# A change to a kernel

A Trainium2 kernel in raw Bass. Each change is traced through the code before it is run; then its result is given, and at the end why.

## The inputs

From the reference program:

~~~python
D_MODEL = 1024
BATCH = 1
SEQ = 256
DEPTH = 2
GRID_W = 64
CTX_LEN = 256
N_MIXERS = 3
N_MOD = 6
EPS = 1e-6
S5_GROUP = 16
S5_GROUPS = D_MODEL // S5_GROUP
S5_STATE = 64
N_DIRS = 2
DT_MIN = 1e-3
DT_MAX = 1e-1
POOL_WINDOWS = (2, 4, 8, 16)
POOL_GROUPS = len(POOL_WINDOWS)
POOL_WIDTH = D_MODEL // POOL_GROUPS
FNET_GROUPS = 4
FNET_WIDTH = D_MODEL // FNET_GROUPS
D_FF = 2816
N_EXPERTS = 8
TOP_K = 2
D_FF_EXPERT = 3584
N_S5_LAYERS = (DEPTH - 1) // N_MIXERS + 1
N_POOL_LAYERS = (DEPTH - 2) // N_MIXERS + 1
N_FNET_LAYERS = (DEPTH - 3) // N_MIXERS + 1
N_DENSE_LAYERS = (DEPTH + 1) // 2
N_MOE_LAYERS = DEPTH // 2
kernel_name = "hybrid_s5_pool_fourier_moe_dit"
~~~

The reference program's inputs, by name, type and shape:

~~~text
x: float32 [1, 256, 1024]
c: float32 [1, 1024]
ctx: float32 [1, 256, 1024]
c_ctx: float32 [1024]
ada_w: float32 [2, 1024, 6144]
ada_b: float32 [2, 6144]
norm_mix: float32 [2, 1024]
norm_ffn: float32 [2, 1024]
norm_final: float32 [1024]
s5_lambda_re: float32 [1, 2, 64, 64]
s5_lambda_im: float32 [1, 2, 64, 64]
s5_log_step: float32 [1, 2, 64]
s5_b_re: float32 [1, 2, 64, 64, 16]
s5_b_im: float32 [1, 2, 64, 64, 16]
s5_c_re: float32 [1, 2, 64, 16, 64]
s5_c_im: float32 [1, 2, 64, 16, 64]
s5_d: float32 [1, 1024]
s5_glu_w: float32 [1, 1024, 1024]
s5_glu_b: float32 [1, 1024]
pool_w: float32 [1, 4, 256, 256]
pool_b: float32 [1, 1024]
pool_scale: float32 [1, 1024]
fnet_w: float32 [0, 1024, 1024]
fnet_b: float32 [0, 1024]
ffn_w_gate: float32 [1, 1024, 2816]
ffn_w_up: float32 [1, 1024, 2816]
ffn_w_down: float32 [1, 2816, 1024]
moe_router: float32 [1, 1024, 8]
moe_w_gate: float32 [1, 8, 1024, 3584]
moe_w_up: float32 [1, 8, 1024, 3584]
moe_w_down: float32 [1, 8, 3584, 1024]
~~~

## The kernel

This version passes the check below. Parts that the changes do not touch are left out, as marked.

~~~python
import concourse.bass as bass
from concourse import mybir
from contextlib import ExitStack
P = 128
D = 1024
SEQ = 256
TT = SEQ // P
KT = D // P
GROUPS, GW, NST = 64, 16, 64
CH = 8
NCH = SEQ // CH
HG = GROUPS // 2
BG = 8
NMOD = 6
DFF = 2816
FC0 = 256
NF0 = DFF // FC0
NE = 8
DFE = 3584
FC1 = 512
NF1 = DFE // FC1
NSLOT = 7
SLOT = 2048
NPIECE = 6
PIECE = 1024
NADA = 3
EPS = 1e-6
SQ = 6
ORD = 7
def build(nc, x_in, ctx_in, cond_in, ada_w, ada_b, norm_mix, norm_ffn, norm_final,
# ... lines 31 to 34 left out
    ALU, ACT, AX = mybir.AluOpType, mybir.ActivationFunctionType, mybir.AxisListType
    MUL, ADD, SUB = ALU.mult, ALU.add, ALU.subtract
    mod_d = nc.dram_tensor("mod_scratch", (2, 2, NMOD * D), F32).ap()
    u_d = nc.dram_tensor("u_scratch", (GROUPS, GW, CH, 2 * NCH), F32).ap()
    t_d = nc.dram_tensor("kernel_scratch", (GROUPS, GW, 240), F32).ap()
    z_d = nc.dram_tensor("z_scratch", (SEQ, D), F32).ap()
    ctx = ExitStack()
    with ctx:
        mem = ctx.enter_context(nc.sbuf_tensor("common_mem", [P, 2560 + P], F32))
        sems = {}
        def S(name):
            if name not in sems:
                sems[name] = ctx.enter_context(nc.semaphore(name))
            return sems[name]
        def at(o, *dims, of=None):
            n = 1
            for d in dims:
                n *= d
            v = (of or mem)[:, o:o + n]
            if len(dims) == 1:
                return v
            names = "abcd"[:len(dims)]
            return v.rearrange(f"p ({' '.join(names)}) -> p {' '.join(names)}", **{k: d for k, d in zip(names, dims)})
        ident, tri, ones, iota = (at(i * P, P) for i in range(4))
        hlat = at(512, TT, D)
        flag_i = ctx.enter_context(nc.sbuf_tensor("flag", [P, 8], I32))
        small = at(2560, P)
        TOTAL = 52980 - 2560 - P
        with nc.sbuf_tensor("s5_mem", [P, TOTAL], F32) as s5_mem:
# ... lines 64 to 66 left out
        def take(*dims):
            n = 1
            for d in dims:
                n *= d
            o[0] += n
            return at(o[0] - n, *dims, of=era[0])
# ... lines 73 to 82 left out
        tmp = at(U_off, 32, GROUPS, of=s5_mem)
        M_off = o[0]
        M_sb = take(2, BG, P)
        S_rhs = take(2, HG, NCH)
        ut = at(M_off, 2, TT, D, of=s5_mem)
        P_re = take(BG, CH, GW)
        P_im = take(BG, CH, GW)
        C_sb = take(2, GROUPS, GW)
        Bp_sb = take(2, GROUPS, GW)
        Bb_sb = take(2, GROUPS + 1, GW)
        pw = take(4, GROUPS, CH)
        T_sb = take(4, 2, 240)
        DU_off = o[0]
        y_in = take(BG, CH, GW)
        y_sb = take(CH, BG * GW)
        stage = at(DU_off, 4, 512, of=s5_mem)
        N_off = o[0]
        tmpP = take(BG, CH, GW)
        tmpG = take(BG, CH, GW)
        Npow = at(N_off, CH + 1, 2, GROUPS, of=s5_mem)
        LT = take(2, 2, GROUPS)
        sc4 = take(2, 2, HG)
        sc2 = take(2, HG)
        D_sb = take(GROUPS // 4)
        DD = take(GROUPS // 4, GW)
# ... lines 108 to 112 left out
        LATE = 18000
        late_mem = ctx.enter_context(nc.sbuf_tensor("late_mem", [P, LATE], F32))
# ... lines 115 to 134 left out
        with nc.sbuf_tensor("before_glu", [P, TOTAL - LATE - KT * D], F32), nc.sbuf_tensor("glu_sb", [P, KT, D], F32) as glu_sb:
            pass
        F32R = mybir.dt.float32r
        def parts(name, *dims):
            return ctx.enter_context(nc.sbuf_tensor(name, [P, *dims], F32R))
        x_hi, x_lo = parts("x_hi", KT, SEQ), parts("x_lo", KT, SEQ)
        h_hi, h_lo = parts("h_hi", 4, P), parts("h_lo", 4, P)
        ring = ctx.enter_context(nc.sbuf_tensor("weight_ring", [P, NSLOT, SLOT], F32))
        w_hi, w_lo = parts("w_hi", NPIECE, PIECE), parts("w_lo", NPIECE, PIECE)
        bank = [ctx.enter_context(nc.psum_tensor(f"bank{i}", [P, 512], F32)) for i in range(8)]
        def psum(i, *dims):
            v = bank[i][:, :]
            names = "abcd"[:len(dims)]
            return v.rearrange(f"p ({' '.join(names)}) -> p {' '.join(names)}", **{k: d for k, d in zip(names, dims)})
# ... lines 149 to 151 left out
        ADA_UNITS = 2 * 3 * KT
        FFN_UNITS = 3 * NF0
        FFN_PIECES = 2 * FFN_UNITS
        FFN_LOADS = [len(range(s, FFN_UNITS, 6)) for s in range(6)] + [0]
        ORDER = []
# ... lines 157 to 161 left out
        EXPERT_UNITS, EXPERT_PIECES = len(ORDER), 2 * len(ORDER)
        assert EXPERT_UNITS % NSLOT == 0 and EXPERT_PIECES % NPIECE == 0 and FFN_PIECES % NPIECE == 0
        def ffn_pieces(kind, c):
            if kind == "down":
                return FFN_PIECES if isinstance(c, int) and c == NF0 - 1 else 6 * c + 10
            if isinstance(c, int) and c == 0:
                return {"gate": 2, "up": 4}[kind]
            return 6 * c + {"gate": 0, "up": 2}[kind]
        def expert_pieces(i, kind, c):
            return i * EXPERT_PIECES + (FFN_PIECES + 2 * (ORDER.index((kind, c, 1)) + 1))
        @block.sync
        def _(sp):
# ... lines 174 to 191 left out
            sp.dma_start(glu_sb[:, 2:KT], glu_v[:, 2:KT]).then_inc(S("glu_in"), 16)
            sp.wait_ge(S("mod_out"), 6 * 64)
            sp.wait_ge(S("y_done"), 2)
            sp.dma_start(glu_sb[:, 0:2], glu_v[:, 0:2]).then_inc(S("glu_in"), 16)
# ... lines 196 to 202 left out
            def ffn_load(kind, c, m, before):
                s = m % 6
                if before is not None:
                    sp.wait_ge(S("low"), before)
                if kind == "down":
                    dst = ring[:, s].rearrange("p (f n) -> p f n", f=2)
                    src = w_down[bass.ds(c * FC0, FC0), :].rearrange("(f p) n -> p f n", p=P)
                else:
                    dst = ring[:, s].rearrange("p (k n) -> p k n", k=KT)
                    src = (gate_v if kind == "gate" else up_v)[:, :, bass.ds(c * FC0, FC0)]
                sp.dma_start(dst, src).then_inc(full[s], 16)
            ffn_load("gate", 0, 0, None)
            ffn_load("up", 0, 1, None)
# ... lines 216 to 224 left out
            def expert_loads(i, e):
                for r, (kind, c, half) in enumerate(ORDER):
# ... lines 227 to 238 left out
                    else:
                        src = gates[kind][bass.ds(e, 1), half * 512:(half + 1) * 512, cols].rearrange("o (k p) n -> p (o k) n", p=P)
                        dst = ring[:, s].rearrange("p (k n) -> p k n", k=4)
                    sp.dma_start(dst, src).then_inc(full[s], 16)
            expert_loads(0, 0)
            with sp.Fori(1, NE) as i:
# ... lines 245 to 247 left out
            with sp.If(more):
                with sp.Fori(NE, 2 * NE) as i:
                    expert_loads(i, i - NE)
        @block.gpsimd
        def _(pool):
            def g_table(b):
                g0, q = b * BG, b % 4
                G = slice(g0, g0 + BG)
                Cr, Ci = (C_sb[:, j, G].unsqueeze(2).to_broadcast([P, BG, CH, GW]) for j in range(2))
                W = [pw[:, j, G].unsqueeze(3).to_broadcast([P, BG, CH, GW]) for j in range(4)]
                if b >= 4:
                    pool.wait_ge(S("y_done"), 1)
                gr, gi = (t[:, q * BG:(q + 1) * BG] for t in (G_re, G_nim))
                k = 6 * b
                nc.gpsimd.tensor_tensor(gr, Cr, W[0], MUL).then_inc(S("g_chain"), 1)
                nc.gpsimd.tensor_tensor(tmpG, Ci, W[2], MUL).then_inc(S("g_chain"), 1)
                pool.wait_ge(S("g_chain"), k + 2)
                nc.gpsimd.tensor_tensor(gr, gr, tmpG, ADD).then_inc(S("g_chain"), 1)
                nc.gpsimd.tensor_tensor(gi, Cr, W[2], MUL).then_inc(S("g_chain"), 1)
                pool.wait_ge(S("g_chain"), k + 4)
                nc.gpsimd.tensor_tensor(tmpG, Ci, W[3], MUL).then_inc(S("g_chain"), 1)
                pool.wait_ge(S("g_chain"), k + 5)
                nc.gpsimd.tensor_tensor(gi, gi, tmpG, ADD).then_inc(S("g_chain"), 1)
                pool.wait_ge(S("g_chain"), k + 6)
            pool.wait_ge(S("pw_ready"), 1)
            pool.wait_ge(S("c_in"), 32)
            for b in range(4):
                g_table(b)
            for b in (4, 5):
                Br, Bi = (Bp_sb[:, j, b * BG:(b + 1) * BG].unsqueeze(2).to_broadcast([P, BG, CH, GW]) for j in range(2))
                W = [pw[:, j, b * BG:(b + 1) * BG].unsqueeze(3).to_broadcast([P, BG, CH, GW]) for j in range(4)]
                pool.wait_ge(S("pt_done"), 4 * b)
                k = 5 * (b - 4)
                nc.gpsimd.tensor_tensor(P_re, Br, W[0], MUL).then_inc(S("p_chain"), 1)
                nc.gpsimd.tensor_tensor(tmpG, Bi, W[2], MUL).then_inc(S("p_chain"), 1)
                pool.wait_ge(S("p_chain"), k + 2)
                nc.gpsimd.tensor_tensor(P_re, P_re, tmpG, ADD).then_inc(S("p_chain"), 1)
                nc.gpsimd.tensor_tensor(P_im, Br, W[1], MUL).then_inc(S("p_chain"), 1)
                pool.wait_ge(S("p_chain"), k + 4)
                nc.gpsimd.tensor_tensor(tmpG, Bi, W[0], MUL).then_inc(S("p_chain"), 1)
                pool.wait_ge(S("p_chain"), k + 5)
                nc.gpsimd.tensor_tensor(P_im, P_im, tmpG, ADD).then_inc(S("P_ready"), 1)
                pool.wait_ge(S("P_ready"), b + 1)
            for b in (4, 5):
                g_table(b)
        @block.scalar
        def _(act):
            def copy(dst, src, name, n=1):
                nc.scalar.activation(dst, src, ACT.Copy).then_inc(S(name), n)
            act.wait_ge(S("cond_in"), 16)
            nc.scalar.activation(cs[:, 1], cs[:, 0], ACT.Silu).then_inc(S("cond_silu"), 1)
            act.wait_ge(S("lam_in"), 48)
            nc.scalar.activation(tmp[:, 3], tmp[:, 2], ACT.Exp).then_inc(S("step_exp"), 1)
            def squares(src, junk, where, name):
                for t in range(TT):
                    nc.scalar.activation(junk[:, t], src[:, t], ACT.Square, accum_out=where[:, t:t + 1]).then_inc(S(name), 1)
            act.wait_ge(S("x_in"), 32)
            squares(hlat, bc[:, 0:2], small[:, 0:2], "sq0")
            squares(ut[:, 1], bc[:, 2:4], small[:, 2:4], "sq0")
            def mod_bias(n):
                l, r = n // 3, n % 3
                for q in range(4):
                    act.dma_start(adab[32 * q:32 * q + 2, n % 2],
                                  ada_b[l:l + 1, r * 2048 + q * 512:r * 2048 + (q + 1) * 512].to_broadcast([2, 512])).then_inc(S(f"adab_in{n % 2}"), 16)
            def mod_out(n):
                l, r = n // 3, n % 3
                act.wait_ge(S("mod_sb_full"), 4 * (n + 1))
                for q in range(4):
                    act.dma_start(mod_d[l, :, r * 2048 + q * 512:r * 2048 + (q + 1) * 512],
                                  mod_sb[32 * q:32 * q + 2, :]).then_inc(S("mod_out"), 16)
                if n + 2 < 6:
                    mod_bias(n + 2)
            def rows(dst, src, name):
                act.dma_start(dst, src.to_broadcast([P, D])).then_inc(S(name), 16)
            mod_bias(0)
            mod_bias(1)
            act.wait_ge(S("ms0"), 1)
            nc.scalar.activation(small[:, 4:8], small[:, 4:8], ACT.Sqrt).then_inc(S("rt0"), 1)
            mod_out(0)
            act.wait_ge(S("mod_out"), 64)
            act.wait_ge(S("sq0"), 4)
            rows(bc[:, 0], mod_d[0, 0:1, 0:D], "bc_in")
# ... lines 330 to 332 left out
            rows(at(DU_off, D, of=s5_mem), norm_mix[0:1, :], "bc_in")
            def p_evac(b):
                if b >= 2:
                    act.wait_ge(S("e_done"), b - 1)
                for j in range(4):
                    n = 4 * b + j
                    act.wait_ge(S("pt_done"), n + 1)
                    nc.scalar.activation(E_sb[:, b % 2, 2 * j:2 * j + 2], psum(2 + n % 2, 2, 2, P), ACT.Copy).then_inc(S("pt_out"), 1)
            def u_evac():
                for k in range(KT):
                    act.wait_ge(S("ut_done"), k + 1)
                    if k >= 4:
                        act.wait_ge(S(f"u_out{k % 4}"), 16 * (k // 4))
                    if k == 0:
                        act.wait_ge(S("u_ready"), 4)
                    nc.scalar.activation(stage[:, k % 4].rearrange("p (b s a) -> p s b a", b=CH, s=2),
                                         psum(2 + k % 2, 2, CH, NCH), ACT.Copy).then_inc(S("ut_out"), 1)
                    act.wait_ge(S("ut_out"), k + 1)
                    act.dma_start(u_d[k * 8:(k + 1) * 8].rearrange("g h b a -> (g h) (b a)"), stage[:, k % 4]).then_inc(S(f"u_out{k % 4}"), 16)
                for k in range(4):
                    act.wait_ge(S(f"u_out{k}"), 16 * KT // 4)
                for c in range(CH):
                    act.dma_start(U_sb[c * GW:(c + 1) * GW], u_d[:, :, CH - 1 - c, :].rearrange("g h a -> h g a")).then_inc(S("U_in"), 16)
            def e_evac(b):
                q = b % 4
                if b == 4:
                    act.wait_ge(S("srhs_done"), 2)
                for j in range(2):
                    n = 2 * b + j
                    act.wait_ge(S("e_bank"), n + 1)
                    src = psum(6 + j, 4, 2, 2 * NCH)
                    dst = e_sb.rearrange("p i r g -> p g r i")[:, q * BG + 4 * j:q * BG + 4 * j + 4]
                    nc.scalar.activation(dst[0:64], src[0:64], ACT.Copy).then_inc(S("e_out"), 1)
                    for s in range(2):
                        back = src[64:P, :, :, s * NCH:(s + 1) * NCH][:, :, :, ::-1]
                        nc.scalar.activation(dst[64:P, :, :, s * NCH:(s + 1) * NCH], back, ACT.Copy).then_inc(S("e_out"), 1)
            def kernels_to_dram(h):
                act.wait_ge(S("T_ready"), 12 * (h + 1))
                for q in range(4):
                    act.dma_start(t_d[h * HG + q:(h + 1) * HG:4].rearrange("m h n -> h m n"),
                                  T_sb[32 * q:32 * q + GW].rearrange("p b j n -> p (b j) n")).then_inc(S("t_out"), 16)
            def toeplitz_in(b):
                if b % 4 == 0:
                    act.wait_ge(S("t_out"), 16 * (b + 4))
                if b >= 2:
                    act.wait_ge(S("m_done"), b)
                for c in range(CH):
                    act.dma_start(M_sb[c * GW:(c + 1) * GW].rearrange("p b g n -> p (b g) n"),
                                  t_d[b * BG:(b + 2) * BG, :, c * GW:c * GW + P].rearrange("g h n -> h g n")).then_inc(S("M_in"), 16)
            def s_copy():
                src = e_sb[:, NCH - 1:2 * NCH - 1].rearrange("p i r g -> p r g i")
                nc.scalar.activation(S_rhs[0:64], src[0:64], ACT.Copy).then_inc(S("srhs_done"), 1)
                nc.scalar.activation(S_rhs[64:P], src[64:P][:, :, :, ::-1], ACT.Copy).then_inc(S("srhs_done"), 1)
            def y_gelu(h):
                act.wait_ge(S("y_ready"), 2 * (h + 1))
                nc.scalar.activation(y_sb, y_sb, ACT.Gelu_apprx_tanh).then_inc(S("z_ready"), 1)
                act.wait_ge(S("z_ready"), h + 1)
                for q in range(4):
                    c0 = (h * HG + q * BG) * GW
                    act.dma_start(z_d.rearrange("(b a) c -> a b c", b=CH)[:, :, c0:c0 + BG * GW],
                                  y_sb[32 * q:32 * q + 32]).then_inc(S("z_out"), 16)
            p_evac(0)
            p_evac(1)
            u_evac()
            kernels_to_dram(0)
            toeplitz_in(0)
            e_evac(0)
            p_evac(2)
            mod_out(1)
            e_evac(1)
            p_evac(3)
            e_evac(2)
            e_evac(3)
            toeplitz_in(2)
            p_evac(4)
            p_evac(5)
            mod_out(2)
            act.wait_ge(S("scan_done"), 1)
            s_copy()
            mod_out(3)
            y_gelu(0)
            e_evac(4)
            p_evac(6)
            e_evac(5)
            p_evac(7)
            e_evac(6)
            e_evac(7)
            kernels_to_dram(1)
            mod_out(4)
            toeplitz_in(4)
            toeplitz_in(6)
            mod_out(5)
            act.wait_ge(S("scan_done"), 2)
            s_copy()
            y_gelu(1)
            def high(n, b, slot, half, slot_loads=None):
                if slot_loads is not None:
                    act.wait_ge(full[slot], slot_loads)
                if not (isinstance(n, int) and n < NPIECE):
                    act.wait_ge(S("piece_used"), n - (NPIECE - 1))
                nc.scalar.activation(w_hi[:, b], ring[:, slot, half * PIECE:(half + 1) * PIECE], ACT.Copy).then_inc(S("high"), 1)
            def ffn_high(m, slot, loads):
                for half in range(2):
                    high(2 * m + half, (2 * slot + half) % NPIECE, slot, half, 16 * loads if half == 0 else None)
            act.wait_ge(S("z_out"), 128)
            for t in range(TT):
                act.dma_start(z_tok[:, t], z_d[t * P:(t + 1) * P, :]).then_inc(S("z_in"), 16)
            act.wait_ge(S("mod_out"), 6 * 64)
            rows(bd[:, 0], glu_b, "rows_a")
            rows(bd[:, 1], mod_d[0, 0:1, 2 * D:3 * D], "rows_a")
            rows(bd[:, 2], mod_d[0, 0:1, 4 * D:5 * D], "rows_a")
            rows(bd[:, 3], norm_ffn[0:1, :], "rows_a")
            rows(bd[:, 4], mod_d[0, 0:1, 3 * D:4 * D], "rows_a")
            rows(bd[:, 5], mod_d[0, 0:1, 5 * D:6 * D], "rows_a")
            for j in range(4):
                act.wait_ge(S("zt_done"), j + 1)
                nc.scalar.activation(zT[:, 2 * j:2 * j + 2], psum(j % 2, 2, SEQ), ACT.Copy).then_inc(S("zt_out"), 1)
            for j in range(4):
                act.wait_ge(S("gate_in"), j + 1)
                v = u_tok.rearrange("p t (c n) -> p (t c) n", c=2)[:, j]
# ... lines 453 to 460 left out
            def xT_evac(base, bks):
                for j in range(4):
                    act.wait_ge(S("xt_done"), base + j + 1)
                    nc.scalar.activation(xT[:, 2 * j:2 * j + 2], psum(bks[j % 2], 2, SEQ), ACT.Copy).then_inc(S("xt_out"), 1)
            for j in range(4):
                act.wait_ge(S("xt_done"), j + 1)
                nc.scalar.activation(x_hi[:, 2 * j:2 * j + 2], psum(j % 2, 2, SEQ), ACT.Copy).then_inc(S("x_hi"), 1)
            def ffn_silu(c):
                act.wait_ge(S("piece_used"), ffn_pieces("gate", c))
                if not (isinstance(c, int) and c == 0):
                    act.wait_ge(S("f_h"), c)
                nc.scalar.activation(sg, bank[4][:, :], ACT.Silu).then_inc(S("f_silu"), 1)
            def ffn_hT(c):
                act.wait_ge(S("f_tr"), c + 1)
                if not (isinstance(c, int) and c == 0):
                    act.wait_ge(S("piece_used"), ffn_pieces("down", c - 1))
                nc.scalar.activation(h_hi[:], psum(6, 4, P), ACT.Copy).then_inc(S("f_hT"), 1)
            def ffn_chunk(c, s, loads):
                m = 3 * c - 1
                ffn_high(m, s, loads[0])
                ffn_high(m + 1, (s + 1) % 6, loads[1])
                ffn_silu(c)
                ffn_hT(c - 1)
                ffn_high(m + 2, (s + 2) % 6, loads[2])
# ... lines 485 to 518 left out
            def gather_out(half, n):
                act.wait_ge(S(f"gather{half}"), n)
                nc.scalar.activation(x_hi[:, 4 * half:4 * half + 4, 0:P], psum(7, 4, P), ACT.Copy).then_inc(S(f"gather_hi{half}"), 1)
            def expert(i, k):
                def highs(units):
                    for r in units:
                        for half in range(2):
                            s = r % NSLOT
                            loads = None
                            if half == 0:
                                loads = i * (16 * EXPERT_UNITS // NSLOT) + 16 * (FFN_LOADS[s] + r // NSLOT + 1)
                            high(i * EXPERT_PIECES + (FFN_PIECES + 2 * r + half), (2 * r + half) % NPIECE, s, half, loads)
                def silu(c):
                    act.wait_ge(S("piece_used"), expert_pieces(i, "gate", c))
                    if not (isinstance(i, int) and i == 0 and c == 0):
                        act.wait_ge(S("x_h"), i * NF1 + c)
                    nc.scalar.activation(sg, bank[c % 2][:, :], ACT.Silu).then_inc(S("x_silu"), 1)
                def hTs(c):
                    act.wait_ge(S("x_tr"), i * NF1 + c + 1)
                    act.wait_ge(S("piece_used"), expert_pieces(i, "down", c - 1) if c else i * EXPERT_PIECES + FFN_PIECES)
                    nc.scalar.activation(h_hi[:], psum(6, 4, P), ACT.Copy).then_inc(S("x_hT"), 1)
                r = 0
                for c in range(NF1):
# ... lines 542 to 549 left out
                    if c == 2:
                        act.wait_ge(S("seltr"), i + 1)
                        nc.scalar.activation(selT, bank[7][:, 0:2 * P].rearrange("p (t n) -> p t n", t=2), ACT.Copy).then_inc(S("selT_out"), 1)
                    r += 4
                    if c:
# ... lines 555 to 561 left out
            def y_out(i, k):
                if isinstance(i, int) and i == 0:
                    act.wait_ge(S("moe_init"), 1)
                    act.sem_inc(S("Y_out"), 2)
                    return
                act.wait_ge(S("piece_used"), i * EXPERT_PIECES + FFN_PIECES)
                act.wait_ge(S("scat_pe"), i * 4 + 4 * k)
                for j in range(2):
                    nc.scalar.activation(Ysb[:, j * 512:(j + 1) * 512], bank[4 + j][:, :], ACT.Copy).then_inc(S("Y_out"), 1)
            gather_out(0, 1)
            gather_out(1, 1)
# ... lines 573 to 591 left out
        def _(pe):
            mm, tr = nc.tensor.matmul, nc.tensor.transpose
            def ada(first, last):
                for u in range(first, last):
                    n, k = u // KT, u % KT
                    if u == 0:
                        pe.wait_ge(S("cond_silu"), 1)
                    if n >= 2 and k == 0:
                        pe.wait_ge(S("mod_sb_full"), 4 * (n - 1))
                    pe.wait_ge(ada_full[u % NADA], 16 * (u // NADA + 1))
                    for q in range(4):
                        ins = mm(bank[n % 2][32 * q:32 * q + 2, :], cs[:, 1, k], ring_a[:, u % NADA, q * 512:(q + 1) * 512],
                                 start=k == 0, stop=k == KT - 1, tile_position=(0, 32 * q), skip_group_check=True)
                    ins.then_inc(S("ada_used"), 1)
            def p_transpose(b):
                pe.wait_ge(S("P_ready"), b + 1)
                for j in range(4):
                    n = 4 * b + j
                    if n >= 2 and b == 0 or b > 0:
                        pe.wait_ge(S("pt_out"), n - 1)
                    if b == 2 and j == 0:
                        pe.wait_ge(S("ut_out"), KT)
                    for i in range(4):
                        g, t = 2 * j + i // 2, (P_re, P_im)[i % 2]
                        ins = tr(psum(2 + n % 2, 4, P)[:, i], t[:, g].rearrange("p k h -> p (k h)"), ident)
                    ins.then_inc(S("pt_done"), 1)
            def u_transpose():
                pe.wait_ge(S("u_ready"), 4)
                pe.wait_ge(S("pt_out"), 8)
                for k in range(KT):
                    if k >= 2:
                        pe.wait_ge(S("ut_out"), k - 1)
                    for i in range(4):
                        ins = tr(psum(2 + k % 2, 4, P)[:, i], ut[:, 1 - i // 2, i % 2, k * P:(k + 1) * P], ident)
                    ins.then_inc(S("ut_done"), 1)
            def e_matmul(b):
                pe.wait_ge(S("U_in"), 16 * CH)
                pe.wait_ge(S("pt_out"), 4 * (b + 1))
                for j in range(2):
                    if b >= 1:
                        pe.wait_ge(S("e_out"), 3 * (2 * (b - 1) + j + 1))
                    if b == 4:
                        pe.wait_ge(S("y_ready"), 2)
                    for i in range(8):
                        g, r = 4 * j + i // 2, i % 2
                        ins = mm(psum(6 + j, 8, 2 * NCH)[:, i], E_sb[:, b % 2, g, r], U_sb[:, b * BG + g], start=True, stop=True)
                    ins.then_inc(S("e_bank"), 1)
                    if j:
                        pe.wait_ge(S("e_bank"), 2 * (b + 1))
                        pe.sem_inc(S("e_done"), 1)
            def kernels(b):
                if b < 6:
                    pe.wait_ge(S("g_chain"), 6 * (b + 1))
                else:
                    pe.wait_ge(S("g_dve"), b - 5)
                if b >= 1:
                    pe.wait_ge(S("T_ready"), 3 * b)
                if b == 4:
                    pe.wait_ge(S("yi_out"), 2)
                for d in range(2):
                    rows = slice(64 * d, 64 * d + 64)
                    for g in range(BG):
                        q, j = g % 4, g // 4
                        lhs = [Bb_sb[rows, r, b * BG + g:b * BG + g + 2].rearrange("p g h -> p (g h)") for r in range(2)]
                        dst = psum(4 + d, 4, P)[32 * q:32 * q + 32, j]
                        for r, t in enumerate((G_re, G_nim)):
                            ins = mm(dst, lhs[r], t[rows, b % 4 * BG + g].rearrange("p k h -> p (k h)"),
                                     start=r == 0, stop=r == 1, tile_position=(64 * d, 32 * q), skip_group_check=True)
                ins.then_inc(S("tk_done"), 1)
            def inside(b):
                pe.wait_ge(S("M_in"), 16 * CH * (b // 2 + 1))
                pe.wait_ge(S("T_ready"), 3 * (b // 4 * 4 + 4))
                for g in range(BG):
                    q = b % 4
                    ins = mm(psum(4 + g // 4, 4, P)[32 * q:32 * q + 32, g % 4], U_sb[:, b * BG + g, NCH:2 * NCH], M_sb[:, b % 2, g],
                             start=True, stop=True, tile_position=(0, 32 * q), skip_group_check=True)
                ins.then_inc(S("m_done"), 1)
            def from_states(h):
                pe.wait_ge(S("srhs_done"), 2 * (h + 1))
                if h:
                    pe.wait_ge(S("y_ready"), 2)
                for g in range(BG):
                    for q in range(4):
                        for r, t in enumerate((G_re, G_nim)):
                            n = q * BG + g
                            ins = mm(psum(6 + g // 4, 4, P)[32 * q:32 * q + 32, g % 4], S_rhs[:, r, n], t[:, n].rearrange("p k h -> p (k h)"),
                                     start=r == 0, stop=r == 1, tile_position=(0, 32 * q), skip_group_check=True)
                ins.then_inc(S("y_done"), 1)
            pe.wait_ge(S("consts_in"), 16)
            ada(0, 8)
            p_transpose(0)
            p_transpose(1)
            u_transpose()
            for b in range(4):
                kernels(b)
                ada(8 + 2 * b, 10 + 2 * b)
            e_matmul(0)
            ada(16, 19)
            p_transpose(2)
            e_matmul(1)
            ada(19, 21)
            p_transpose(3)
            e_matmul(2)
            ada(21, 24)
            e_matmul(3)
            inside(0)
            inside(1)
            p_transpose(4)
            ada(24, 28)
            inside(2)
            inside(3)
            p_transpose(5)
            ada(28, 36)
            from_states(0)
            e_matmul(4)
            ada(36, 38)
            p_transpose(6)
            e_matmul(5)
            ada(38, 40)
            p_transpose(7)
            e_matmul(6)
            e_matmul(7)
            for b in range(4, 8):
                kernels(b)
                ada(32 + 2 * b, 34 + 2 * b)
            for b in range(4, 8):
                inside(b)
            from_states(1)
            def transpose_rows(src, done, read, base):
                for j in range(4):
                    if j >= 2:
                        pe.wait_ge(S(read), base + j - 1)
                    for i in range(4):
                        ins = tr(psum(j % 2, 4, P)[:, i], src[:, i % 2, (2 * j + i // 2) * P:(2 * j + i // 2 + 1) * P], ident)
                    ins.then_inc(S(done), 1)
            pe.wait_ge(S("z_in"), 32)
            pe.wait_ge(S("mod_sb_full"), 24)
# ... lines 729 to 740 left out
            pe.wait_ge(S("x_lo"), 4)
            def product(dst, x, w, start, stop):
                (xh, xl), (wh, wl) = x, w
                mm(dst, xh, wh, start=start, stop=False)
                mm(dst, xh, wl, start=False, stop=False)
                return mm(dst, xl, wh, start=False, stop=stop)
            def piece(b, o, n):
                return w_hi[:, b, o:o + n], w_lo[:, b, o:o + n]
            def ffn_in(bk, n, b):
                for half in range(2):
                    pe.wait_ge(S("low"), n + (half + 1))
                    for t in range(TT):
                        for k in range(4):
                            kk = 4 * half + k
                            ins = product(bank[bk][:, t * FC0:(t + 1) * FC0], (x_hi[:, kk, t * P:(t + 1) * P], x_lo[:, kk, t * P:(t + 1) * P]),
                                          piece((b + half) % NPIECE, k * FC0, FC0), t == 0 and kk == 0, t == 1 and kk == KT - 1)
                    ins.then_inc(S("piece_used"), 1)
            def ffn_gate(c, m, b):
                if not (isinstance(c, int) and c == 0):
                    pe.wait_ge(S("f_silu"), c)
                ffn_in(4, 2 * m, b)
            def ffn_up(c, m, b):
                if not (isinstance(c, int) and c == 0):
                    pe.wait_ge(S("f_h"), c)
                ffn_in(5, 2 * m, b)
            def ffn_tr(c):
                pe.wait_ge(S("f_h"), c + 1)
                if not (isinstance(c, int) and c == 0):
                    pe.wait_ge(S("f_hl"), c)
                for i in range(4):
                    ins = tr(psum(6, 4, P)[:, i], h_sb[:, (i % 2) * FC0 + (i // 2) * P:(i % 2) * FC0 + (i // 2 + 1) * P], ident)
                ins.then_inc(S("f_tr"), 1)
            def ffn_down(c, m, b, first=False, last=False):
                pe.wait_ge(S("f_hl"), c + 1)
                for f in range(2):
                    pe.wait_ge(S("low"), 2 * m + (f + 1))
                    for j in range(4):
                        t, n = j // 2, j % 2
                        ins = product(bank[j][:, :], (h_hi[:, 2 * f + t], h_lo[:, 2 * f + t]), piece((b + f) % NPIECE, n * 512, 512),
                                      first and f == 0, last and f == 1)
                    ins.then_inc(S("piece_used"), 1)
            def ffn_chunk(c, b, first=False):
                ffn_gate(c, 3 * c - 1, b)
                ffn_tr(c - 1)
                ffn_up(c, 3 * c, (b + 2) % NPIECE)
                ffn_down(c - 1, 3 * c + 1, (b + 4) % NPIECE, first=first)
# ... lines 787 to 820 left out
            M_ = rb[:, 8]
# ... lines 822 to 826 left out
            def gather(half, n, zero=False):
                if half == 0:
                    pe.wait_ge(S("sel_ready"), n)
                else:
                    pe.wait_ge(S("gather_lo0"), n)
                for k in range(4):
                    for t in range(TT):
                        kk = 4 * half + k
                        ins = mm(psum(7, 4, P)[:, k], u_tok[:, t, kk * P:(kk + 1) * P], sel[:, t], start=t == 0, stop=t == 1)
                ins.then_inc(S(f"gather{half}"), 1)
            def scatter(r, n, y):
                if y is not None:
                    pe.wait_ge(S("Y_out"), y)
                if not (isinstance(n, int) and n == 0):
                    pe.wait_ge(S("scat_acc"), n)
                t, c = r // 2, r % 2
                mm(bank[7][:, :], selT[:, t], Ysb[:, c * 512:(c + 1) * 512], start=True, stop=True).then_inc(S("scat_pe"), 1)
            def expert(i, k):
                zero = isinstance(i, int) and i == 0
                def unit(kind, c, half):
                    return 2 * ORDER.index((kind, c, half))
                def ready(n):
                    pe.wait_ge(S("low"), i * EXPERT_PIECES + (FFN_PIECES + n + 1))
                def gate_up(kind, c):
                    back = 0 if c == 0 else 1
                    if not (zero and c - back <= 0):
                        pe.wait_ge(S("x_silu" if kind == "gate" else "x_h"), i * NF1 + c - back)
                    bk = (0 if kind == "gate" else 2) + c % 2
                    for kk in range(0, KT, 2):
                        n = unit(kind, c, kk // 4) + kk % 4 // 2
                        ready(n)
                        for k in (kk, kk + 1):
                            ins = product(bank[bk][:, :], (x_hi[:, k, 0:P], x_lo[:, k, 0:P]),
                                          piece(n % NPIECE, (k % 2) * FC1, FC1), k == 0, k == KT - 1)
                        ins.then_inc(S("piece_used"), 1)
                def trans(c):
                    pe.wait_ge(S("x_h"), i * NF1 + c + 1)
                    if not (zero and c == 0):
                        pe.wait_ge(S("x_hl"), i * NF1 + c)
                    for f in range(4):
                        ins = tr(psum(6, 4, P)[:, f], h_sb[:, f * P:(f + 1) * P], ident)
                    ins.then_inc(S("x_tr"), 1)
                def down(c, fs):
                    if fs[0] == 0:
                        pe.wait_ge(S("x_hl"), i * NF1 + c + 1)
                        if c == 0:
                            pe.wait_ge(S("Y_out"), 2 * i + 2 + 2 * k)
                    for f in fs:
                        n = unit("down", c, f // 2) + f % 2
                        ready(n)
                        for h in range(2):
                            ins = product(bank[4 + h][:, :], (h_hi[:, f], h_lo[:, f]), piece(n % NPIECE, h * 512, 512),
                                          c == 0 and f == 0, c == NF1 - 1 and f == 3)
                        ins.then_inc(S("piece_used"), 1)
# ... lines 881 to 920 left out
        def _(dve):
            V = nc.vector
            tt, ts, stt = V.tensor_tensor, V.tensor_scalar, V.scalar_tensor_tensor
            chain = [0]
            def link(ins, more=None):
                chain[0] += 1
                ins.then_inc(S("dve_chain"), 1)
                dve.wait_ge(S("dve_chain"), chain[0])
# ... lines 929 to 1005 left out
            def p_table(b):
                G = slice(b * BG, (b + 1) * BG)
                Br, Bi = (Bp_sb[:, j, G].unsqueeze(2).to_broadcast([P, BG, CH, GW]) for j in range(2))
                W = [pw[:, j, G].unsqueeze(3).to_broadcast([P, BG, CH, GW]) for j in range(4)]
                if b:
                    dve.wait_ge(S("pt_done"), 4 * b)
                tt(P_re, Br, W[0], MUL)
                link(tt(tmpP, Bi, W[2], MUL))
                link(tt(P_re, P_re, tmpP, ADD))
                tt(P_im, Br, W[1], MUL)
                link(tt(tmpP, Bi, W[0], MUL))
                tt(P_im, P_im, tmpP, ADD).then_inc(S("P_ready"), 1)
                dve.wait_ge(S("P_ready"), b + 1)
            def inverse_rms(cols, sq, n, name):
                dve.wait_ge(S(f"sq{name}"), n)
                src = small[:, 0:4] if name == 0 else cols
                ts(cols, src, 1.0 / D, EPS, MUL, ADD).then_inc(S(f"ms{name}"), 1)
                dve.wait_ge(S(f"rt{name}"), 1)
                link(V.reciprocal(cols, cols))
            def mod_add(n):
                dve.wait_ge(S("ada_used"), KT * (n + 1))
                dve.wait_ge(S(f"adab_in{n % 2}"), 64 * (n // 2 + 1))
                if n:
                    dve.wait_ge(S("mod_out"), 64 * n)
                for q in range(4):
                    r = slice(32 * q, 32 * q + 2)
                    tt(mod_sb[r], bank[n % 2][r, :], adab[r, n % 2], ADD).then_inc(S("mod_sb_full"), 1)
# ... lines 1033 to 1047 left out
            for q in range(4):
                r = slice(32 * q, 32 * q + 32)
                ins = tt(DD[r], D_sb[r].unsqueeze(2).to_broadcast([32, GROUPS // 4, GW]),
                         ident[r, 32 * q:32 * q + GW].unsqueeze(1).to_broadcast([32, GROUPS // 4, GW]), MUL)
            link(ins)
            def kernels_out(b):
                dve.wait_ge(S("tk_done"), b + 1)
                if b >= 4:
                    dve.wait_ge(S("t_out"), 64)
                T_b = T_sb[:, b % 4]
                V.tensor_copy(T_b[:, :, 0:P], psum(5, 4, P)[:, 0:2]).then_inc(S("T_ready"), 1)
                V.tensor_copy(T_b[:, :, P:240], psum(4, 4, P)[:, 0:2, GW:P]).then_inc(S("T_ready"), 1)
                dve.wait_ge(S("T_ready"), 3 * b + 2)
                link(tt(T_b[:, :, P - GW:P], T_b[:, :, P - GW:P], psum(4, 4, P)[:, 0:2, 0:GW], ADD))
                tt(T_b[:, :, P - GW:P], T_b[:, :, P - GW:P], DD[:, 2 * b:2 * b + 2], ADD).then_inc(S("T_ready"), 1)
            def inside_out(h):
                dve.wait_ge(S("m_done"), 4 * (h + 1))
                for j in range(2):
                    V.tensor_copy(y_in[:, 4 * j:4 * j + 4], psum(4 + j, 4, CH, GW)).then_inc(S("yi_out"), 1)
            def scan(h):
                dve.wait_ge(S("e_out"), 24 * (h + 1))
                L8 = LT[:, :, :, h * HG:(h + 1) * HG]
                base = h * 3 * (2 * NCH - 2)
                for i in range(1, 2 * NCH - 1):
                    prev = e_sb[:, i - 1].unsqueeze(2).to_broadcast([P, 2, 2, HG])
                    tt(sc4, prev, L8, MUL).then_inc(S("scan"), 1)
                    dve.wait_ge(S("scan"), i * 3 + base - 2)
                    tt(sc2, sc4[:, 0], e_sb[:, i], ADD).then_inc(S("scan"), 1)
                    dve.wait_ge(S("scan"), i * 3 + base - 1)
                    tt(e_sb[:, i], sc2, sc4[:, 1], ADD).then_inc(S("scan"), 1)
                    dve.wait_ge(S("scan"), i * 3 + base)
                dve.sem_inc(S("scan_done"), 1)
            def y_out(h):
                dve.wait_ge(S("y_done"), h + 1)
                dve.wait_ge(S("yi_out"), 2 * (h + 1))
                if h:
                    dve.wait_ge(S("z_out"), 64)
                for j in range(2):
                    tt(y_sb[:, :, 64 * j:64 * j + 64].rearrange("p b (g h) -> p g b h", g=4), psum(6 + j, 4, CH, GW),
                       y_in[:, 4 * j:4 * j + 4], ADD).then_inc(S("y_ready"), 1)
            def g_table(b):
                G = slice(b * BG, (b + 1) * BG)
                Cr, Ci = (C_sb[:, j, G].unsqueeze(2).to_broadcast([P, BG, CH, GW]) for j in range(2))
                W = [pw[:, j, G].unsqueeze(3).to_broadcast([P, BG, CH, GW]) for j in range(4)]
                gr, gi = (t[:, b % 4 * BG:(b % 4 + 1) * BG] for t in (G_re, G_nim))
                dve.wait_ge(S("y_done"), 1)
                tt(gr, Cr, W[0], MUL)
                link(tt(tmpP, Ci, W[2], MUL))
                link(tt(gr, gr, tmpP, ADD))
                tt(gi, Cr, W[2], MUL)
                link(tt(tmpP, Ci, W[3], MUL))
                tt(gi, gi, tmpP, ADD).then_inc(S("g_dve"), 1)
                dve.wait_ge(S("g_dve"), b - 5)
            p_table(2)
            for b in range(4):
                kernels_out(b)
            mod_add(1)
            p_table(3)
            mod_add(2)
            scan(0)
            inside_out(0)
            mod_add(3)
            y_out(0)
            p_table(6)
            g_table(6)
            g_table(7)
            p_table(7)
            mod_add(4)
            for b in range(4, 8):
                kernels_out(b)
            mod_add(5)
            scan(1)
            inside_out(1)
            y_out(1)
            dve.wait_ge(S("rows_a"), 96)
            quarters = lambda v: v.rearrange("p t (c n) -> p (t c) n", c=2)
            uq, zq, hq, aq = quarters(u_tok), quarters(z_tok), quarters(hlat), quarters(acc)
            half = lambda row, j: row[:, (j % 2) * 512:(j % 2 + 1) * 512]
            for j in range(4):
                dve.wait_ge(S("glu_pe"), j + 1)
                tt(uq[:, j], bank[4 + j][:, :], half(bd[:, 0], j), ADD).then_inc(S("gate_in"), 1)
            for j in range(4):
                dve.wait_ge(S("sigm"), j + 1)
                dve.wait_ge(S("z_in"), 32)
# ... lines 1132 to 1137 left out
            def norm(cols, name, shift, scale, gain, rows, count, done, n):
                inverse_rms(cols, None, 2, name)
                dve.wait_ge(S(rows), count)
                link(stt(scale, scale, 1.0, gain, ADD, MUL))
                for t in range(TT):
                    link(stt(u_tok[:, t], hlat[:, t], cols[:, t:t + 1], scale, MUL, MUL))
                    link(tt(u_tok[:, t], u_tok[:, t], shift, ADD))
                dve.sem_inc(S(done), n)
            norm(small[:, 8:10], 1, bd[:, 4], bd[:, 2], bd[:, 3], "rows_a", 96, "u1_ready", 2)
            def low(n, b, slot, half):
                dve.wait_ge(S("high"), n + 1)
                tt(w_lo[:, b], ring[:, slot, half * PIECE:(half + 1) * PIECE], w_hi[:, b].bitcast(F32), SUB).then_inc(S("low"), 1)
            def ffn_low(m, slot):
                for half in range(2):
                    low(2 * m + half, (2 * slot + half) % NPIECE, slot, half)
# ... lines 1153 to 1157 left out
            def ffn_h(c):
                dve.wait_ge(S("f_silu"), c + 1)
                dve.wait_ge(S("piece_used"), ffn_pieces("up", c))
                if not (isinstance(c, int) and c == 0):
                    dve.wait_ge(S("f_tr"), c)
                tt(h_sb, sg, bank[5][:, :], MUL).then_inc(S("f_h"), 1)
            def ffn_hl(c):
                dve.wait_ge(S("f_hT"), c + 1)
                tt(h_lo[:], psum(6, 4, P), h_hi[:].bitcast(F32), SUB).then_inc(S("f_hl"), 1)
            def ffn_chunk(c, s):
                ffn_low(3 * c - 1, s)
                ffn_low(3 * c, (s + 1) % 6)
                ffn_hl(c - 1)
                ffn_low(3 * c + 1, (s + 2) % 6)
                ffn_h(c)
# ... lines 1173 to 1194 left out
            R = lambda k: rb[:, k]
# ... lines 1196 to 1204 left out
            def best(src, top, eq, key, idx, mask):
                wide = [P, TT, NE]
                link(V.reduce_max(top, src, AX.X))
                link(tt(eq, src, top.unsqueeze(2).to_broadcast(wide), ALU.is_equal))
                link(tt(key, eq, R(4), MUL))
                link(V.tensor_reduce(idx, key, AX.X, ALU.min))
                link(tt(mask, R(4), idx.unsqueeze(2).to_broadcast(wide), ALU.is_equal))
# ... lines 1212 to 1232 left out
            def select(col, n):
                for t in range(TT):
                    ins = ts(sel[:, t], iota, rankx[:, t, col], None, ALU.is_equal)
                    if t:
                        ins.then_inc(S("sel_ready"), 1)
            def accumulate(r, n, col):
                dve.wait_ge(S("scat_pe"), n)
                stt(aq[:, r], bank[7][:, :], combx[:, r // 2, col], aq[:, r], MUL, ADD).then_inc(S("scat_acc"), 1)
            def gather_low(half, n):
                dve.wait_ge(S(f"gather_hi{half}"), n)
                tt(x_lo[:, 4 * half:4 * half + 4, 0:P], psum(7, 4, P), x_hi[:, 4 * half:4 * half + 4, 0:P].bitcast(F32), SUB).then_inc(S(f"gather_lo{half}"), 1)
            def expert(i, k):
                zero = isinstance(i, int) and i == 0
                def lows(*units):
                    for r in units:
                        for half in range(2):
                            low(i * EXPERT_PIECES + (FFN_PIECES + 2 * r + half), (2 * r + half) % NPIECE, r % NSLOT, half)
                def product_h(c):
                    dve.wait_ge(S("x_silu"), i * NF1 + c + 1)
                    dve.wait_ge(S("piece_used"), expert_pieces(i, "up", c))
                    if not (zero and c == 0):
                        dve.wait_ge(S("x_tr"), i * NF1 + c)
                    tt(h_sb, sg, bank[2 + c % 2][:, :], MUL).then_inc(S("x_h"), 1)
                def h_low(c):
                    dve.wait_ge(S("x_hT"), i * NF1 + c + 1)
                    tt(h_lo[:], psum(6, 4, P), h_hi[:].bitcast(F32), SUB).then_inc(S("x_hl"), 1)
# ... lines 1259 to 1307 left out
def _pool_matrix(np):
    width = 64
    m = np.zeros((4, SEQ, SEQ), np.float32)
    for g, win in enumerate((2, 4, 8, 16)):
        for tok in range(SEQ):
            row, pos = divmod(tok, width)
            lo, hi = max(pos - win // 2, 0), min(pos + win // 2, width)
            m[g, row * width + lo:row * width + hi, tok] = np.float32(1) / np.float32(hi - lo)
            m[g, tok, tok] -= np.float32(1)
    order = np.arange(SEQ).reshape(NCH, CH).T.reshape(-1)
    m = m[:, order][:, :, order]
    return np.ascontiguousarray(m.reshape(4, TT, P, SEQ).transpose(2, 0, 1, 3))
def kernel(x, c, ctx, c_ctx, ada_w, ada_b, norm_mix, norm_ffn, norm_final,
# ... lines 1321 to 1326 left out
    A = np.asarray
    def rows(v):
        return A(v).reshape(NCH, CH, D).transpose(1, 0, 2).reshape(SEQ, D)
    def lam(v):
        return A(v)[0].transpose(0, 2, 1).reshape(P, GROUPS)
    eye = np.eye(P, dtype=np.float32)
    tri = np.triu(np.ones((P, P), np.float32), 1)
    iota = np.tile(np.arange(P, dtype=np.float32), (P, 1))
# ... lines 1335 to 1353 left out
    aps = {k: nc.dram_tensor(k, v.shape, mybir.dt.from_np(v.dtype), kind="ExternalInput").ap() for k, v in arrays.items()}
    out = nc.dram_tensor("out", (SEQ, D), mybir.dt.float32, kind="ExternalOutput").ap()
# ... lines 1356 to 1359 left out
~~~

## The check

Each version is built for the chip and then run in the instruction-level simulator with its race detector on. The run must end, and the outputs must be finite and agree with the reference within bounds. A version can fail by a data race, a semaphore race, a deadlock, NaN or inf, wrong values, a read of memory that it has not written, or a refusal by the build. The simulator fills memory that was never written with NaN and refuses most reads of bytes that still belong to an earlier tile.

## Change 1, to the kernel above

~~~diff
--- before.py
+++ after.py
@@ -92,6 +92,7 @@
         Bb_sb = take(2, GROUPS + 1, GW)
         pw = take(4, GROUPS, CH)
         T_sb = take(4, 2, 240)
+        T_mid = take(4, 2, GW)
         DU_off = o[0]
         y_in = take(BG, CH, GW)
         y_sb = take(CH, BG * GW)
@@ -290,6 +291,12 @@
                 pool.wait_ge(S("P_ready"), b + 1)
             for b in (4, 5):
                 g_table(b)
+            for b in range(4, 8):
+                pool.wait_ge(S("T_copied"), 3 * (b - 3))
+                mid = T_sb[:, b % 4, :, P - GW:P]
+                nc.gpsimd.tensor_tensor(mid, mid, T_mid[:, b % 4], ADD).then_inc(S("p_chain"), 1)
+                pool.wait_ge(S("p_chain"), 10 + b - 3)
+                nc.gpsimd.tensor_tensor(mid, mid, DD[:, 2 * b:2 * b + 2], ADD).then_inc(S("T_ready"), 3)
         @block.scalar
         def _(act):
             def copy(dst, src, name, n=1):
@@ -379,6 +386,12 @@
                 for c in range(CH):
                     act.dma_start(M_sb[c * GW:(c + 1) * GW].rearrange("p b g n -> p (b g) n"),
                                   t_d[b * BG:(b + 2) * BG, :, c * GW:c * GW + P].rearrange("g h n -> h g n")).then_inc(S("M_in"), 16)
+            def kernels_evac(b):
+                act.wait_ge(S("tk_done"), b + 1)
+                T_b = T_sb[:, b % 4]
+                for dst, src in ((T_b[:, :, 0:P], psum(5, 4, P)[:, 0:2]), (T_b[:, :, P:240], psum(4, 4, P)[:, 0:2, GW:P]),
+                                 (T_mid[:, b % 4], psum(4, 4, P)[:, 0:2, 0:GW])):
+                    nc.scalar.activation(dst, src, ACT.Copy).then_inc(S("T_copied"), 1)
             def s_copy():
                 src = e_sb[:, NCH - 1:2 * NCH - 1].rearrange("p i r g -> p r g i")
                 nc.scalar.activation(S_rhs[0:64], src[0:64], ACT.Copy).then_inc(S("srhs_done"), 1)
@@ -394,36 +407,39 @@
             p_evac(0)
             p_evac(1)
             u_evac()
+            e_evac(0)
+            p_evac(2)
             kernels_to_dram(0)
             toeplitz_in(0)
-            e_evac(0)
-            p_evac(2)
-            mod_out(1)
             e_evac(1)
             p_evac(3)
             e_evac(2)
             e_evac(3)
+            mod_out(1)
             toeplitz_in(2)
             p_evac(4)
             p_evac(5)
-            mod_out(2)
             act.wait_ge(S("scan_done"), 1)
             s_copy()
-            mod_out(3)
             y_gelu(0)
+            mod_out(2)
             e_evac(4)
             p_evac(6)
             e_evac(5)
             p_evac(7)
+            mod_out(3)
             e_evac(6)
             e_evac(7)
+            act.wait_ge(S("t_out"), 64)
+            for b in range(4, 8):
+                kernels_evac(b)
             kernels_to_dram(1)
-            mod_out(4)
             toeplitz_in(4)
             toeplitz_in(6)
-            mod_out(5)
             act.wait_ge(S("scan_done"), 2)
             s_copy()
+            mod_out(4)
+            mod_out(5)
             y_gelu(1)
             def high(n, b, slot, half, slot_loads=None):
                 if slot_loads is not None:
@@ -434,10 +450,10 @@
             def ffn_high(m, slot, loads):
                 for half in range(2):
                     high(2 * m + half, (2 * slot + half) % NPIECE, slot, half, 16 * loads if half == 0 else None)
+            act.wait_ge(S("mod_out"), 6 * 64)
             act.wait_ge(S("z_out"), 128)
             for t in range(TT):
                 act.dma_start(z_tok[:, t], z_d[t * P:(t + 1) * P, :]).then_inc(S("z_in"), 16)
-            act.wait_ge(S("mod_out"), 6 * 64)
             rows(bd[:, 0], glu_b, "rows_a")
             rows(bd[:, 1], mod_d[0, 0:1, 2 * D:3 * D], "rows_a")
             rows(bd[:, 2], mod_d[0, 0:1, 4 * D:5 * D], "rows_a")
@@ -644,8 +660,10 @@
                     pe.wait_ge(S("g_chain"), 6 * (b + 1))
                 else:
                     pe.wait_ge(S("g_dve"), b - 5)
-                if b >= 1:
+                if 1 <= b <= 4:
                     pe.wait_ge(S("T_ready"), 3 * b)
+                if b >= 5:
+                    pe.wait_ge(S("T_copied"), 3 * (b - 4))
                 if b == 4:
                     pe.wait_ge(S("yi_out"), 2)
                 for d in range(2):
@@ -684,16 +702,16 @@
             u_transpose()
             for b in range(4):
                 kernels(b)
-                ada(8 + 2 * b, 10 + 2 * b)
+            ada(8, 12)
             e_matmul(0)
-            ada(16, 19)
             p_transpose(2)
+            ada(12, 14)
             e_matmul(1)
-            ada(19, 21)
             p_transpose(3)
+            ada(14, 16)
             e_matmul(2)
-            ada(21, 24)
             e_matmul(3)
+            ada(16, 24)
             inside(0)
             inside(1)
             p_transpose(4)
@@ -701,19 +719,20 @@
             inside(2)
             inside(3)
             p_transpose(5)
-            ada(28, 36)
+            ada(28, 31)
             from_states(0)
             e_matmul(4)
-            ada(36, 38)
+            ada(31, 34)
             p_transpose(6)
             e_matmul(5)
-            ada(38, 40)
+            ada(34, 36)
             p_transpose(7)
             e_matmul(6)
+            ada(36, 40)
             e_matmul(7)
             for b in range(4, 8):
                 kernels(b)
-                ada(32 + 2 * b, 34 + 2 * b)
+            ada(40, 48)
             for b in range(4, 8):
                 inside(b)
             from_states(1)
@@ -1101,22 +1120,20 @@
             p_table(2)
             for b in range(4):
                 kernels_out(b)
+            p_table(3)
             mod_add(1)
-            p_table(3)
+            scan(0)
             mod_add(2)
-            scan(0)
             inside_out(0)
-            mod_add(3)
             y_out(0)
             p_table(6)
             g_table(6)
+            p_table(7)
+            mod_add(3)
             g_table(7)
-            p_table(7)
+            scan(1)
             mod_add(4)
-            for b in range(4, 8):
-                kernels_out(b)
             mod_add(5)
-            scan(1)
             inside_out(1)
             y_out(1)
             dve.wait_ge(S("rows_a"), 96)
~~~

### Trace

1. The diff, hunk by hunk.
- `T_mid = take(4, 2, GW)`: 128 fp32 per partition (512 bytes). It shifts `y_in`, `y_sb`, `stage`, `tmpP`, `tmpG`, `Npow`, `LT`, `sc4`, `sc2`, `D_sb` and `DD`.
- Pool: four trips of two adds on `T_sb`, semaphores `T_copied`, `p_chain`, `T_ready`.
- Scalar: `kernels_evac` reads banks 4 and 5, writes `T_sb` and `T_mid`; `e_evac`, `p_evac`, `mod_out` are reordered; a `t_out` wait of 64 is added.
- Scalar: the `mod_out` wait moves ahead of the `z_out` wait.
- PE `kernels`: waits `T_ready` for b=1..4 and `T_copied` for b=5..7; the `ada` ranges move.
- Vector: `kernels_out(4..7)` goes; `mod_add`, `scan`, `p_table`, `g_table` are reordered.

2. Does the shift break an overlay? `stage` starts at `DU_off`, taken after `T_mid`, and needs 2048 words; `y_in` plus `y_sb` give 1024+1024. `Npow` needs 9*2*64=1152 of the 2048 words of `tmpP` and `tmpG`. `ut` at `M_off` lies before the insertion. These relative overlays survive. The total of `take` rests partly on left-out lines, so it cannot be formed. The later `glu_sb` starts at s5 word 50292-8192=42100; its first two rows wait for `y_done` 2 and `mod_out` 384. The wait for rows 2..7 is left out.

3. Are the new values the old ones? Old code copied bank 5 columns 0..127 and bank 4 columns 16..127, then added bank 4 columns 0..15 and `DD` to columns 112..127. New code copies bank 5 to `T_b[:, :, 0:P]`, bank 4 tail to `P:240` (112 columns each side), and bank 4 head to `T_mid` (2x16). Pool then adds `T_mid` and `DD[:, 2b:2b+2]` (2x16) to the 16 middle columns. Same sums in the same order.

4. Is each operand legal? ACT reads PSUM and writes SBUF in fp32. Pool touches only `T_sb`, `T_mid` and `DD`, all SBUF, as the Trainium skill's PSUM page demands by giving GpSimd no PSUM access. The second add reads what the first wrote on the same partitions, behind a wait.

5. Do the Pool counts fit? `p_chain` receives five increments for b=4 and five for b=5: 10. New b=4 raises it to 11 and waits 10+4-3=11; b=7 raises it to 14 and waits 14. `T_copied` is 3, 6, 9, 12 for b=4..7, all from ACT, matching `3 * (b - 3)`. `T_ready` stands at 12 after DVE's four blocks, then 15, 18, 21, 24. `kernels_to_dram(1)` waits 24, and `inside(4..7)` waits 3*(4+4)=24. `.then_inc(S("T_ready"), 3)` is an engine increment above 1. The overview of the Trainium skill says compute semaphores go by 1; whether that forbids an add of 3 is not spelled out. The kernel's own ACT helper `.then_inc(S(name), n)` carries a general n, which makes it plausible but does not settle it.

6. Can Pool read `DD` before it exists? DVE links the `DD` write before `kernels_out(0)`. ACT waits `T_ready` 12 in `kernels_to_dram(0)`, then much later increments `T_copied`, on which Pool waits. Ordered.

7. Is `T_sb` overwritten while being sent out? Slots 0..3 are read by four DMAs raising `t_out` to 64; `act.wait_ge(S("t_out"), 64)` precedes `kernels_evac(4)`. The second half's DMAs come after that wait, so no other increment can meet it.

8. Banks 4 and 5. `kernels(4)` waits `T_ready` 12 and `yi_out` 2, so `inside_out(0)` has read them. ACT waits `tk_done` 5. `kernels(5)` waits `T_copied` 3, all three ACT reads of b=4; `kernels(7)` waits 9. `inside(4)` waits `T_ready` 24, which follows `T_copied` 12. No overlap.

9. First half, deadlock? PE: `ada(8, 12)`, `e_matmul(0)` needs `pt_out` 4 and `U_in`; `e_evac(0)` needs `e_bank` 1. `p_transpose(2)` needs P_ready 3 and `ut_out` 8; `p_evac(2)` needs `e_done` 1. DVE meanwhile finishes `kernels_out(3)`, so `T_ready` 12 frees `kernels_to_dram(0)`. `p_table(3)` needs `pt_done` 12, given by `p_transpose(2)`; then `p_transpose(3)` needs P_ready 4. `mod_add(1)` needs `ada_used` 16, reached by `ada(14, 16)` afterwards. `ada(16, 24)` at u=16 needs `mod_sb_full` 4 from block 0. `mod_out(1)` needs `mod_sb_full` 8 from `mod_add(1)`. `scan(0)` needs `e_out` 24, four evacuations of six. No cycle.

10. Does writing `e_sb` before the `T_ready` 12 wait expose an alias? `e_bank` 1 follows `kernels(3)`, which waited `T_ready` 9; only `kernels_out(3)` remains, touching `T_sb`, bank 4, bank 5 and `DD`. `e_evac(0)` touches bank 6/7 and `e_sb`. Closed.

11. Middle. `mod_add(2)` needs `ada_used` 24 and `mod_out` 128: `mod_out(1)` was issued before `toeplitz_in(2)`. `inside_out(0)` needs `m_done` 4; `inside(2)` needs `toeplitz_in(2)`, which needs `m_done` 2. `from_states(0)` follows `ada(28, 31)` and `s_copy`; `y_out(0)` gives `y_ready` 2; `y_gelu(0)` proceeds, then `mod_out(2)` needs `mod_sb_full` 12, already given by `mod_add(2)`. u=32 also needs 12.

12. Late middle. `p_table(6)` needs `pt_done` 24. `p_table(7)` needs 28, from `p_transpose(6)`, whose evacuation follows `e_evac(4)`. `mod_add(3)` needs `ada_used` 32 (in `ada(31, 34)`), `adab_in1` 128 from `mod_out(1)`, and `mod_out` 192. `mod_out(3)` then sees 16 and precedes `e_evac(6)`. u=40 needs 16. `tmpP` is safe between the reordered tables: `g_table(6)` ends waiting `g_dve` 1, `p_table(7)` ends waiting `P_ready` 8.

13. Tail. `g_table(7)` precedes `scan(1)`, which needs `e_out` 48 from `e_evac(7)`. `kernels_evac(4..7)` depends on PE, with `g_dve` 1 and 2. `toeplitz_in(6)` needs `m_done` 6; `inside(5)` comes after `ada(40, 48)`. `mod_add(4)` needs `ada_used` 40 and `mod_out` 256. `mod_out(4)` comes after `s_copy`; `mod_add(5)` needs 320; `mod_out(5)` needs `mod_sb_full` 24. Then `inside_out(1)`, `y_out(1)` (`z_out` 64 earlier) and `y_gelu(1)`. It drains. The sync queue's adaLN loads are left out; every `ada` unit still runs once, in order: 0-8, 8-12, 12-14, 14-16, 16-24, 24-28, 28-31, 31-34, 34-36, 36-40, 40-48.

14. Removed waits. DVE lost `tk_done` and `t_out` waits with `kernels_out(4..7)`. `inside_out(1)` overwrites `y_in`, last read by `y_out(0)`: `e_matmul(4)` waited `y_ready` 2 before PE reached `m_done` 8, so order holds. `mod_out` 384 before `z_out` 128 on ACT only swaps two waits whose producers are already issued.

15. Weighing. No printed line yields a fault. The riskiest new access is PE's rewriting of banks 4 and 5 behind ACT's reads, closed by `pe.wait_ge(S("T_copied"), 3 * (b - 4))`. Residual doubt lies in the 512-byte shift against left-out totals and in the increment of 3. The forecast is a pass.

Verdict before the run: it passes the check (chance of passing: 82 in 100).

### Result

The version passed the check.

## Why change 1 passed

A near version was refused by the build:

~~~text
ValueError: I-986 (InstTensorCopy): ins[0], tensor 'bank5', is in PSUM, which the Pool engine (nc.gpsimd) cannot read or write, and the compiler refuses it. Issue this instruction on nc.vector or nc.scalar, or give it a tensor in SBUF
  line 1366, in kernel: build(nc, out=out, **aps)
  line 251, in build: @block.gpsimd
  line 298, in _: nc.gpsimd.tensor_copy(T_b[:, :, 0:P], psum(5, 4, P)[:, 0:2]).then_inc(S("T_ready"), 1)
~~~

From that version to this one (the hunks that bear on the fault; one other is left out):

~~~diff
--- before.py
+++ after.py
@@ -93,4 +93,5 @@
         pw = take(4, GROUPS, CH)
         T_sb = take(4, 2, 240)
+        T_mid = take(4, 2, GW)
         DU_off = o[0]
         y_in = take(BG, CH, GW)
@@ -291,15 +292,10 @@
             for b in (4, 5):
                 g_table(b)
-            pool.wait_ge(S("t_out"), 64)
             for b in range(4, 8):
-                pool.wait_ge(S("tk_done"), b + 1)
-                T_b = T_sb[:, b % 4]
-                mid = T_b[:, :, P - GW:P]
-                nc.gpsimd.tensor_copy(T_b[:, :, 0:P], psum(5, 4, P)[:, 0:2]).then_inc(S("T_ready"), 1)
-                nc.gpsimd.tensor_copy(T_b[:, :, P:240], psum(4, 4, P)[:, 0:2, GW:P]).then_inc(S("T_ready"), 1)
-                pool.wait_ge(S("T_ready"), 3 * b + 2)
-                nc.gpsimd.tensor_tensor(mid, mid, psum(4, 4, P)[:, 0:2, 0:GW], ADD).then_inc(S("p_chain"), 1)
+                pool.wait_ge(S("T_copied"), 3 * (b - 3))
+                mid = T_sb[:, b % 4, :, P - GW:P]
+                nc.gpsimd.tensor_tensor(mid, mid, T_mid[:, b % 4], ADD).then_inc(S("p_chain"), 1)
                 pool.wait_ge(S("p_chain"), 10 + b - 3)
-                nc.gpsimd.tensor_tensor(mid, mid, DD[:, 2 * b:2 * b + 2], ADD).then_inc(S("T_ready"), 1)
+                nc.gpsimd.tensor_tensor(mid, mid, DD[:, 2 * b:2 * b + 2], ADD).then_inc(S("T_ready"), 3)
         @block.scalar
         def _(act):
@@ -391,4 +387,10 @@
                     act.dma_start(M_sb[c * GW:(c + 1) * GW].rearrange("p b g n -> p (b g) n"),
                                   t_d[b * BG:(b + 2) * BG, :, c * GW:c * GW + P].rearrange("g h n -> h g n")).then_inc(S("M_in"), 16)
+            def kernels_evac(b):
+                act.wait_ge(S("tk_done"), b + 1)
+                T_b = T_sb[:, b % 4]
+                for dst, src in ((T_b[:, :, 0:P], psum(5, 4, P)[:, 0:2]), (T_b[:, :, P:240], psum(4, 4, P)[:, 0:2, GW:P]),
+                                 (T_mid[:, b % 4], psum(4, 4, P)[:, 0:2, 0:GW])):
+                    nc.scalar.activation(dst, src, ACT.Copy).then_inc(S("T_copied"), 1)
             def s_copy():
                 src = e_sb[:, NCH - 1:2 * NCH - 1].rearrange("p i r g -> p r g i")
@@ -429,4 +431,7 @@
             e_evac(6)
             e_evac(7)
+            act.wait_ge(S("t_out"), 64)
+            for b in range(4, 8):
+                kernels_evac(b)
             kernels_to_dram(1)
             toeplitz_in(4)
@@ -656,6 +661,8 @@
                 else:
                     pe.wait_ge(S("g_dve"), b - 5)
-                if b >= 1:
+                if 1 <= b <= 4:
                     pe.wait_ge(S("T_ready"), 3 * b)
+                if b >= 5:
+                    pe.wait_ge(S("T_copied"), 3 * (b - 4))
                 if b == 4:
                     pe.wait_ge(S("yi_out"), 2)
~~~

The weakest place is the move of `kernels_out(4..7)` off the Vector engine, because its inputs lie in banks 4 and 5. The near version issued `nc.gpsimd.tensor_copy(T_b[:, :, 0:P], psum(5, 4, P)[:, 0:2])`, and the build refused it, naming `bank5` and the Pool engine. The message states the rule, and the PSUM skill page agrees: GpSimd cannot touch PSUM.

In this version `kernels_evac` makes all three PSUM reads with `nc.scalar.activation`. The third one puts the first 16 columns of each of bank 4's first two 128-column blocks into `T_mid`. Pool then adds only `T_mid` and `DD` into `T_sb`, all in SBUF.

The handover is ordered. Pool waits `T_copied` 3, 6, 9, 12. It orders its two adds with `p_chain` 11 to 14, after the 10 increments of its two P tables. It raises `T_ready` from 12 to 24 in steps of 3, which meets `kernels_to_dram(1)` and `inside(4..7)`.

PE refills banks 4 and 5 for b=5..7 only after `pe.wait_ge(S("T_copied"), 3 * (b - 4))`, and it starts `inside(4)` only at `T_ready` 24. `act.wait_ge(S("t_out"), 64)` keeps the reused `T_sb` slots from being overwritten during the first transfer out.

The trace in hindsight. Steps 4, 5 and 8 decide it: Pool operands only in SBUF, the recounted `p_chain`, `T_copied` and `T_ready` values, and the `T_copied` wait before PE refills banks 4 and 5. The near version's refusal bears out step 4.

The pass settles, for the build and simulator, the two doubts of step 15: the 512-byte shift fits, and `.then_inc(S("T_ready"), 3)` is accepted. Behaviour on the chip is not run.

Step 2 could not form the space total, and step 13 could not see the sync queue's adaLN loads. Both rested partly on left-out lines.

To carry over. When work on a matmul result moves to Pool, check that every operand of each Pool instruction is in SBUF. Then check that PE's next write to the bank waits for the engine that now evacuates it, here through `T_copied`.
